# A change to a kernel

A Trainium2 kernel in Tile. Each change is traced through the code before it is run; then its result is given, and at the end why.

## The inputs

From the reference program:

~~~python
D_MODEL = 1024
BATCH = 1
SEQ = 512
DEPTH = 2
CTX_LEN = 256
GRID_W = 64
SSD_D_INNER = 2 * D_MODEL
SSD_HEADDIM = 64
SSD_HEADS = SSD_D_INNER // SSD_HEADDIM
SSD_GROUPS = 8
SSD_HPG = SSD_HEADS // SSD_GROUPS
SSD_STATE = 128
SSD_CONV = 5
SSD_CHUNK = 128
SSD_GN = SSD_GROUPS * SSD_STATE
XBC_WIDTH = SSD_D_INNER + 2 * SSD_GN
POOL_WIDTH = D_MODEL
POOL_WINDOWS = (2, 4, 8, 16)
POOL_GROUP = POOL_WIDTH // len(POOL_WINDOWS)
FFN_HIDDEN = -(-(8 * D_MODEL) // (3 * 256)) * 256
IN_COLS = SSD_D_INNER + XBC_WIDTH + 2 * SSD_HEADS + POOL_WIDTH + 2 * D_MODEL
IN_SPLITS = (SSD_D_INNER,
             SSD_D_INNER + XBC_WIDTH,
             SSD_D_INNER + XBC_WIDTH + 2 * SSD_HEADS,
             SSD_D_INNER + XBC_WIDTH + 2 * SSD_HEADS + POOL_WIDTH)
EPS = 1e-6
kernel_name = "hybrid_ssd_pool_dit_block"
_drawn_inputs = setup_inputs
def setup_inputs(seed: int = 0) -> dict:
    key = jax.random.key(seed)
    ks = jax.random.split(key, 24)
    f32 = jnp.float32
    def nrm(k, shape, scale):
        return jax.random.normal(k, shape, f32) * scale
    H = SSD_HEADS
    dt0 = jnp.exp(jax.random.uniform(ks[10], (DEPTH, 2, H), f32, minval=math.log(1e-3), maxval=math.log(1e-1)))
    return {
        "x": nrm(ks[0], (BATCH, SEQ, D_MODEL), 1.0),
        "c": nrm(ks[1], (BATCH, D_MODEL), 1.0),
        "ctx": nrm(ks[2], (BATCH, CTX_LEN, D_MODEL), 1.0),
        "c_ctx": nrm(ks[3], (D_MODEL,), 1.0),
        "w_ada": nrm(ks[4], (DEPTH, D_MODEL, 6 * D_MODEL), 0.5 * D_MODEL ** -0.5),
        "b_ada": nrm(ks[5], (DEPTH, 6 * D_MODEL), 0.02),
        "g_mix": 1.0 + nrm(ks[6], (DEPTH, D_MODEL), 0.05),
        "w_in": nrm(ks[7], (DEPTH, D_MODEL, IN_COLS), D_MODEL ** -0.5),
        "conv_w": nrm(ks[8], (DEPTH, SSD_CONV, XBC_WIDTH), SSD_CONV ** -0.5),
        "conv_b": nrm(ks[9], (DEPTH, XBC_WIDTH), 0.02),
        "dt_bias": dt0 + jnp.log(-jnp.expm1(-dt0)),
        "a_log": jnp.log(jax.random.uniform(ks[11], (DEPTH, 2, H), f32, minval=1.0, maxval=16.0)),
        "d_skip": 1.0 + nrm(ks[12], (DEPTH, 2, H), 0.05),
        "ssd_norm_w": 1.0 + nrm(ks[13], (DEPTH, SSD_D_INNER), 0.05),
        "w_ssd_out": nrm(ks[14], (DEPTH, SSD_D_INNER, D_MODEL), SSD_D_INNER ** -0.5),
        "pool_w": nrm(ks[15], (DEPTH, len(POOL_WINDOWS), POOL_GROUP, POOL_GROUP), POOL_GROUP ** -0.5),
        "pool_scale": 1.0 + nrm(ks[16], (DEPTH, POOL_WIDTH), 0.1),
        "w_pool_out": nrm(ks[17], (DEPTH, POOL_WIDTH, D_MODEL), POOL_WIDTH ** -0.5),
        "w_out": nrm(ks[18], (DEPTH, D_MODEL, D_MODEL), D_MODEL ** -0.5),
        "g_ffn": 1.0 + nrm(ks[19], (DEPTH, D_MODEL), 0.05),
        "w_gate_up": nrm(ks[20], (DEPTH, D_MODEL, 2 * FFN_HIDDEN), D_MODEL ** -0.5),
        "w_down": nrm(ks[21], (DEPTH, FFN_HIDDEN, D_MODEL), FFN_HIDDEN ** -0.5),
        "g_final": 1.0 + nrm(ks[22], (D_MODEL,), 0.05),
    }
def setup_inputs(seed=0):
    import zlib
    import numpy as np
    out = dict(_drawn_inputs(seed))
    spreads = {}
    factors = {'ctx': 8.0,
     'c_ctx': 6.357,
     'g_mix': 2.716,
     'conv_b': 8.0,
     'd_skip': 8.0,
     'ssd_norm_w': 4.934,
     'pool_scale': 2.696,
     'g_ffn': 2.734}
    for name, (base, spread) in spreads.items():
        noise = np.random.default_rng([zlib.crc32(name.encode()), seed]).standard_normal(out[name].shape)
        drawn = base * np.exp(spread * noise) if base else spread * noise
        out[name] = __import__('jax').numpy.asarray(drawn.astype(out[name].dtype))
    for name, factor in factors.items():
        out[name] = (out[name] * factor).astype(out[name].dtype)
    return out
~~~

## The kernel

This version passes the check below. Parts that the changes do not touch are left out, as marked.

~~~python
from contextlib import ExitStack
import numpy as np
import concourse.bass as bass
import concourse.tile as tile
from concourse import mybir
from concourse._compat import with_exitstack
F32 = mybir.dt.float32
F32R = mybir.dt.float32r
AF = mybir.ActivationFunctionType
ALU = mybir.AluOpType
PSUM = bass.MemoryType.PSUM
DRAM = bass.MemoryType.DRAM
P = 128
LAT, CTX = 512, 256
W = LAT + CTX
KT = 8
CO = 514
CW = CO + CTX
GROUPS = 8
EPS = 1e-6
HID = 2816
HT = HID // P
FPARTS = ((0, 8), (8, 8), (16, 6))
C_GMIX, C_GFFN, C_CW, C_CB, C_D0, C_D1 = 0, 8, 16, 176, 208, 224
C_SW, C_PS, C_BADA, C_DTB, C_ALOG, C_GFIN = 240, 256, 264, 312, 313, 377
NPK = 385
M_ID, M_LE, M_GE, M_GT, M_LT, M_ONE, M_MEAN, M_GMEAN = (i * P for i in range(8))
# ... lines 28 to 30 left out
SLOT = 2600.0
class _W:
    def __init__(self, k, src, n, lo):
        self.k, self.src, self.n, self.lo, self.t = k, src, n, lo, None
    def get(self):
        if self.t is None:
            self.t = self.k.load_w(self.src, self.n, self.lo)
        return self.t
class _K:
    def __init__(self, ctx, tc):
        self.tc, self.nc = tc, tc.nc
        self.uid = 0
        self.side, self.t = [], 0.0
        self.cst = ctx.enter_context(self.pool("cst", 1))
        self.wp = ctx.enter_context(self.pool("wp", 2))
        self.ps = ctx.enter_context(tc.tile_pool(name="ps", bufs=1, space=PSUM))
        self.dr = ctx.enter_context(tc.tile_pool(name="dr", bufs=1, space=DRAM))
    def pool(self, name, bufs, side="left"):
        return self.tc.tile_pool(name=name, bufs=bufs, side=side, reuse_waits="tile")
    def nm(self, s):
        self.uid += 1
        return f"{s}_{self.uid}"
    def tile(self, pool, tag, bufs, shape, dt=F32):
        return pool.tile(shape, dt, tag=tag, bufs=bufs, name=self.nm(tag))
    def psum(self, tag):
        return self.ps.tile([P, 512], F32, tag=tag, bufs={"pl": 2, "py": 2}.get(tag, 1), name=self.nm(tag))
    def dscr(self, name, shape):
        return self.dr.tile(shape, F32, tag=name, name=name)
    def load_w(self, src, n, lo_eng):
        nc = self.nc
        raw = self.tile(self.wp, "raw", 3, [P, 1024])
        nc.sync.dma_start(raw[:, :n], src)
        hi = self.tile(self.wp, "whi", 2, [P, 1024], F32R)
        lo = self.tile(self.wp, "wlo", 2, [P, 1024], F32R)
        nc.scalar.copy(hi[:, :n], raw[:, :n])
        e = nc.vector if lo_eng == "V" else nc.gpsimd
        e.tensor_tensor(lo[:, :n], raw[:, :n], hi[:, :n].bitcast(F32), op=ALU.subtract)
        return hi, lo
    def W(self, src, n=1024, lo="V"):
        return _W(self, src, n, lo)
    def tick(self):
        self.t = 0.0
        for g in list(self.side):
            if next(g, StopIteration) is StopIteration:
                self.side.remove(g)
    def drain(self):
        while self.side:
            self.tick()
    def mm3(self, o, w, off, act, c0, c1, first, last, m=P):
        T = self.nc.tensor
        hi, lo = w.get()
        wh, wl = hi[:, off:off + m], lo[:, off:off + m]
        ah, al = act
        T.matmul(o, wh, ah[:, c0:c1], start=first, stop=False)
        T.matmul(o, wl, ah[:, c0:c1], start=False, stop=False)
        T.matmul(o, wh, al[:, c0:c1], start=False, stop=last)
        self.t += 3 * (c1 - c0) / 2.37
        if self.t >= SLOT:
            self.tick()
    def run(self, items, nxt=None):
        for i, it in enumerate(items):
            it["w"].get()
            n = items[i + 1]["w"] if i + 1 < len(items) else nxt
            if n is not None:
                n.get()
            acts, m = it["acts"], it.get("m", P)
            offs = it.get("offs") or [k * m for k in range(len(acts))]
            for c0, c1 in it["rg"]:
                if c0 >= LAT:
                    o = self.psum("pc")[:m, :c1 - c0]
                else:
                    o = self.psum("pl")[:m, :c1 - c0]
                for k, a in enumerate(acts):
                    self.mm3(o, it["w"], offs[k], a, c0, c1, k == 0, k == len(acts) - 1, m)
                it["ev"](o, c0, c1)
FULL = ((0, LAT), (LAT, W))
LATR = ((0, LAT),)
CTXR = ((LAT, W),)
HALVES = (((0, 256),), ((256, 512),))
@with_exitstack
def tile_hybrid_ssd_pool_dit(ctx, tc, xin, cond, wada, pk, win, wdt, wso, wpw, wpo, wo, wgu, wdn,
                             masks, rcount, out):
    nc = tc.nc
    V, A, G, T = nc.vector, nc.scalar, nc.gpsimd, nc.tensor
    K = _K(ctx, tc)
    ctx.enter_context(tc.manual_schedule(engines={mybir.EngineType.PE}))
    cst = K.cst
    mk = cst.tile([P, 8 * P], F32, name="mk")
    nc.sync.dma_start(mk[:], masks)
    ident = mk[:, M_ID:M_ID + P]
    epst = cst.tile([P, 1], F32, name="epst")
    V.memset(epst[:], EPS)
    cnd = cst.tile([P, KT, 2], F32, name="cnd")
    nc.sync.dma_start(cnd[:], cond)
    scnd = cst.tile([P, KT, 32], F32, name="scnd")
# ... lines 126 to 128 left out
    for l in range(2):
        t = cst.tile([P, NPK], F32, name=f"pk{l}")
        nc.sync.dma_start(t[:], pk[l])
        pks.append(t)
        mods.append(cst.tile([P, 6, KT, 2], F32, name=f"mod{l}"))
        d = cst.tile([P, 16], F32, name=f"dsk{l}")
        G.tensor_tensor(d[:], t[:, C_D0:C_D0 + 16], t[:, C_D1:C_D1 + 16], op=ALU.add)
        dsk.append(d)
        a = cst.tile([P, 64], F32, name=f"aneg{l}")
# ... lines 138 to 141 left out
    def adaln_section(l, s, pool, bufs):
        acc = K.psum("py")[:, :256]
        for k in range(KT):
            for hf in range(2):
                w = K.tile(pool, "wada", bufs, [P, 512])
                c0 = s * 1024 + hf * 512
                nc.sync.dma_start(w[:], wada[l, k * P:(k + 1) * P, c0:c0 + 512])
                for q in range(2):
                    j = 2 * hf + q
                    T.matmul(acc[32 * j:32 * j + 32, :], scnd[:, k, :], w[:, q * 256:(q + 1) * 256],
                             start=k == 0, stop=k == KT - 1, tile_position=(0, 32 * j), skip_group_check=True)
                yield
        row = K.tile(pool, "adarow", 1, [P, 256])
        V.tensor_copy(row[:], acc)
        yield
        tp = K.psum("py")
        for h in range(2):
            T.transpose(tp[:, h * P:(h + 1) * P], row[:, h * P:(h + 1) * P], ident)
        m = mods[l][:, s]
        b = pks[l][:, C_BADA + s * KT:C_BADA + (s + 1) * KT]
        for h in range(2):
            V.tensor_tensor(m[:, h::2, :],
                            tp[:, h * P:(h + 1) * P].rearrange("p (j c) -> p j c", c=32)[:, :, 0:2],
                            b[:, h::2].unsqueeze(2).to_broadcast([P, 4, 2]), op=ALU.add)
        if s in scaled:
            g = pks[l][:, scaled[s]:scaled[s] + KT].unsqueeze(2).to_broadcast([P, KT, 2])
            V.scalar_tensor_tensor(m, m, 1.0, g, op0=ALU.add, op1=ALU.mult)
        yield
    def adaln(secs, pool, bufs):
        for l, s in secs:
            yield from adaln_section(l, s, pool, bufs)
    class Rms:
        def __init__(self, pool, c0, c1):
            self.pool, self.c0, self.c1, self.acc = pool, c0, c1, None
        def add(self, t):
            c0, c1 = self.c0, self.c1
            q = K.tile(self.pool, "tmp", 4, [P, W])
            A.activation(q[:, c0:c1], t[:, c0:c1], AF.Square)
            if self.acc is None:
                self.acc = q
            else:
                G.tensor_tensor(self.acc[:, c0:c1], self.acc[:, c0:c1], q[:, c0:c1], op=ALU.add)
        def fin(self, mask):
            c0, c1 = self.c0, self.c1
            r = K.tile(self.pool, "tmp", 4, [P, W])
            for a in range(c0, c1, 512):
                b = min(c1, a + 512)
                o = K.psum("pcb")[:, :b - a]
                T.matmul(o, mk[:, mask:mask + P], self.acc[:, a:b], start=True, stop=True)
                A.activation(r[:, a:b], o, AF.Ln, bias=epst[:])
            A.activation(r[:, c0:c1], r[:, c0:c1], AF.Exp, scale=-0.5)
            return r
    def norm_apply(rms, xt, acts, l, s, j):
        c0, c1 = rms.c0, rms.c1
        r = rms.fin(M_MEAN)
        for k in range(KT):
            t = K.tile(rms.pool, "tmp", 4, [P, W])
            hi, lo = acts[k]
            sh = mods[l][:, s, k, j:j + 1]
            V.scalar_tensor_tensor(t[:, c0:c1], xt[k][:, c0:c1], mods[l][:, s + 1, k, j:j + 1], r[:, c0:c1],
                                   op0=ALU.mult, op1=ALU.mult)
            A.activation(hi[:, c0:c1], t[:, c0:c1], AF.Identity, bias=sh)
            V.scalar_tensor_tensor(lo[:, c0:c1], t[:, c0:c1], sh, hi[:, c0:c1].bitcast(F32),
                                   op0=ALU.add, op1=ALU.subtract)
    def norm_gen(rms, *a):
        yield
        norm_apply(rms, *a)
    def pairs(pool, n=KT):
        return [(K.tile(pool, "h", 16, [P, W], F32R), K.tile(pool, "h", 16, [P, W], F32R)) for _ in range(n)]
    def split(t, hi, lo, n):
        A.copy(hi[:, :n], t[:, :n])
        V.tensor_tensor(lo[:, :n], t[:, :n], hi[:, :n].bitcast(F32), op=ALU.subtract)
    def pool_path(l, acts, cx, dp, first, nxt):
        n = W if cx else LAT
        rg = FULL if cx else LATR
        mdram, D = [], {}
        with K.pool(f"pp{l}", 2) as pp:
            if cx:
                K.side.append(adaln([(0, 2), (0, 4), (0, 3), (0, 5)], pp, 3))
            us = []
            for i in range(2):
                u = pp.tile([P, 912], F32, tag="pu", name=K.nm("pu"))
# ... lines 224 to 230 left out
            def u_item(i):
                gi = i // 2
                u, ul = us[i % 2]
                def ev(o, c0, c1):
                    if c0 == 0:
                        A.copy(ul[:, :, 8:72], o.rearrange("p (r w) -> p r w", w=64))
                    else:
                        A.copy(u[:, 648:904], o)
                    if c1 == n:
                        fin()
                def fin():
                    if gi not in rcs:
                        rcs[gi] = K.tile(pp, "rc", 2, [P, W])
                        nc.sync.dma_start(rcs[gi][:, :n], rcount[gi:gi + 1, :n].to_broadcast([P, n]))
                    rc = rcs[gi]
                    s = K.tile(pp, "sw", 2, [P, 912])
                    e = 912 if cx else 640
                    V.tensor_tensor(s[:, :e - 1], u[:, :e - 1], u[:, 1:e], op=ALU.add)
                    ln = e - 1
                    for st in range(1, gi + 1):
                        sh = 1 << st
                        ln -= sh
                        G.tensor_tensor(s[:, :ln], s[:, :ln], s[:, sh:sh + ln], op=ALU.add)
                    pm = K.tile(pp, "pm", 2, [P, W])
                    o = 8 - (1 << gi)
                    r3 = lambda t: t[:, :LAT].rearrange("p (r w) -> p r w", w=64)
                    V.tensor_tensor(r3(pm), s[:, :640].rearrange("p (r w) -> p r w", w=80)[:, :, o:o + 64], r3(rc),
                                    op=ALU.mult)
                    V.tensor_tensor(r3(pm), r3(pm), ul[:, :, 8:72], op=ALU.subtract)
                    if cx:
                        V.tensor_tensor(pm[:, LAT:], s[:, 640 + o:640 + o + CTX], rc[:, LAT:], op=ALU.mult)
                        V.tensor_tensor(pm[:, LAT:], pm[:, LAT:], u[:, 648:904], op=ALU.subtract)
                    pms[i] = (K.tile(pp, "pq", 20, [P, W], F32R), K.tile(pp, "pq", 20, [P, W], F32R))
                    split(pm, *pms[i], n)
                return dict(w=first if i == 0 and first else K.W(win[l, 48 + i]), acts=acts, rg=rg, ev=ev)
            pww = {}
            def pw_item(gi, ct):
# ... lines 268 to 272 left out
                def ev(o, c0, c1):
                    if c0 == 0:
                        qs[qi] = (K.tile(pp, "pq", 20, [P, W], F32R), K.tile(pp, "pq", 20, [P, W], F32R),
                                  K.tile(pp, "pm", 2, [P, W]))
                    hi, lo, t = qs[qi]
                    A.activation(t[:, c0:c1], o, AF.Copy, scale=pks[l][:, C_PS + qi:C_PS + qi + 1])
                    if c1 == n:
                        split(t, hi, lo, n)
                return dict(w=pww[r], acts=[pms[2 * gi], pms[2 * gi + 1]], offs=[base, base + P], rg=rg, ev=ev)
            def gp_item(c):
                def ev(o, c0, c1):
                    if c0 == 0:
                        ths[c] = K.tile(pp, "th", 3, [P, W])
                    A.activation(ths[c][:, c0:c1], o, AF.Tanh, scale=0.5)
                return dict(w=K.W(win[l, 64 + c]), acts=acts, rg=rg, ev=ev)
            def po_item(c):
                def ev(o, c0, c1):
                    th = ths[c]
                    V.scalar_tensor_tensor(th[:, c0:c1], th[:, c0:c1], 1.0, o, op0=ALU.add, op1=ALU.mult)
                    if c1 == n:
                        d = K.dscr(f"m{c}", [P, W])
                        nc.sync.dma_start(d[:, :n], th[:, :n])
                        mdram.append(d)
                return dict(w=K.W(wpo[l, c]), acts=[qs[k][:2] for k in range(KT)], rg=rg, ev=ev)
            def dt_item():
                def ev(o, c0, c1):
                    if c0 == 0:
                        D["tp"] = tc.tile_pool(name=f"dtmp{l}", bufs=1, reuse_waits="tile")
                        D["tpp"] = D["tp"].__enter__()
                        D["raw"] = D["tpp"].tile([64, W], F32, name=K.nm("dtraw"))
                    A.activation(D["raw"][:, c0:c1], o, AF.Identity, bias=pks[l][:64, C_DTB:C_DTB + 1])
                return dict(w=K.W(wdt[l], 512), acts=acts, m=64, rg=FULL, ev=ev)
# ... lines 305 to 319 left out
    def dt_gen(l, D, dp):
        tp = D["tpp"]
        raw = D["raw"]
# ... lines 323 to 326 left out
        v = tp.tile([P, 384], F32, name=K.nm("dtv"))
        V.tensor_copy(v[:], t[:, :384])
        e = tp.tile([P, 384], F32, name=K.nm("dte"))
# ... lines 330 to 332 left out
        q = tp.tile([P, 384], F32, name=K.nm("dtq"))
# ... lines 334 to 336 left out
        dt = dp.tile([P, 6, 64], F32, name=K.nm("dt"))
        V.scalar_tensor_tensor(dt[:].rearrange("p a b -> p (a b)"), v[:], 0.0, q[:], op0=ALU.max, op1=ALU.add)
        da = tp.tile([P, 2, 6, 32], F32, name=K.nm("da"))
# ... lines 340 to 343 left out
        for _ in range(5):
# ... lines 345 to 349 left out
        aj = dp.tile([P, 6, 64], F32, name=K.nm("aj"))
# ... lines 351 to 354 left out
        dec = dp.tile([P, 2, 6, 32], F32, name=K.nm("dec"))
# ... lines 356 to 359 left out
        wend = dp.tile([P, 6, 64], F32, name=K.nm("wend"))
# ... lines 361 to 367 left out
        ar = tp.tile([64, W], F32, name=K.nm("ar"))
# ... lines 369 to 374 left out
        V.tensor_copy(ar[:, LAT:], t2[:64, :CTX])
        A.activation(er[:], ar[:], AF.Exp)
        nc.sync.dma_start(arow[:].rearrange("c r t -> r c t"), ar[:].rearrange("r (c t) -> r c t", t=P))
        nc.sync.dma_start(erow[:], er[:])
        D.update(dt=dt, aj=aj, dec=dec, wend=wend, arow=arow, erow=erow)
    def ssd_gen(l, g, cvs, z, D, pool, yndram):
        full = l == 0
        n = W if full else LAT
        x, B, C = (cvs["x0"], cvs["x1"]), cvs["B"], cvs["C"]
        h0 = 4 * g
        off = lambda c: P * c if c < 4 else CO + P * (c - 4)
        tok, cs, wts, dst = {}, {}, {}, {}
        order = (4, 5, 0, 1, 2, 3)
        eorder = order if full else order[2:]
        y = []
        bank = {}
        dirs = {3: (1,), 0: (0,)}
        def s1(c):
            o = off(c)
            tr = K.psum("ptr")
            for i, s in enumerate((x[0], x[1], B)):
                T.transpose(tr[:, i * P:(i + 1) * P], s[:, o:o + P], ident)
            tk = K.tile(pool, "tok", 6, [P, 384])
            A.copy(tk[:], tr[:, :384])
            tok[c] = tk
            xw = K.tile(pool, "xw", 2, [P, 2, 4, 64])
            ds = dirs.get(c, (0, 1))
            d0, nd = ds[0], len(ds)
            G.tensor_tensor(xw[:, d0:d0 + nd],
                            tk[:, :256].rearrange("p (h q) -> p h q", h=4).unsqueeze(1).to_broadcast([P, nd, 4, 64]),
                            D["wend"][:, c, :].rearrange("p (d h) -> p d h", d=2)[:, d0:d0 + nd, h0:h0 + 4]
                            .unsqueeze(3).to_broadcast([P, nd, 4, 64]), op=ALU.mult)
            cs[c] = xw
        def step(d, dst_, src, c):
            t = K.tile(pool, "sct", 2, [P, 256])
            G.tensor_tensor(t[:].rearrange("p (h q) -> p h q", h=4),
                            cs[src][:, d, :].rearrange("p (h q) -> p h q", h=4),
                            D["dec"][:, d, c, h0:h0 + 4].unsqueeze(2).to_broadcast([P, 4, 64]), op=ALU.mult)
            V.tensor_tensor(cs[dst_][:, d, :], cs[dst_][:, d, :], t[:], op=ALU.add)
        def s2(c):
            ds = dirs.get(c, (0, 1))
            c0, c1 = ds[0] * 256, (ds[-1] + 1) * 256
            xw = cs[c]
            st = K.psum("pst")
            T.matmul(st[:, c0:c1], tok[c][:, 256:384], xw[:].rearrange("p d h q -> p (d h q)")[:, c0:c1],
                     start=True, stop=True)
            s_ = K.tile(pool, "cs", 6, [P, 2, 256])
            A.copy(s_[:].rearrange("p d q -> p (d q)")[:, c0:c1], st[:, c0:c1])
            cs[c] = s_
            if c == 5:
                step(0, 5, 4, 5)
                step(1, 4, 5, 4)
            elif c in (0, 1, 2):
                step(0, c, 5 if c == 0 else c - 1, c)
            elif c == 3:
                for b in (3, 2, 1):
                    step(1, b, 4 if b == 3 else b + 1, b)
        def cb(c):
            o = off(c)
            ab = K.tile(pool, "ab", 3, [P, 2, 4, P])
            for d in range(2):
                r0 = d * 32 + h0
                nc.sync.dma_start(ab[:, d], D["arow"][c:c + 1, r0:r0 + 4, :].to_broadcast([P, 4, P]))
            ajv = D["aj"][:, c, :].rearrange("p (d h) -> p d h", d=2)[:, :, h0:h0 + 4]
            G.tensor_tensor(ab[:], ab[:], ajv.unsqueeze(3).to_broadcast([P, 2, 4, P]), op=ALU.subtract)
            abf = ab[:].rearrange("p d h i -> p d (h i)")
            V.tensor_tensor(abf[:, 0], abf[:, 0], abf[:, 1], op=ALU.min)
            A.activation(abf[:, 0], abf[:, 0], AF.Exp)
            tr = K.psum("pcb")
            T.matmul(tr[:, :P], B[:, o:o + P], C[:, o:o + P], start=True, stop=True)
            cm = K.tile(pool, "cbm", 2, [P, 2, P])
            V.tensor_tensor(cm[:], tr[:, :P].unsqueeze(1).to_broadcast([P, 2, P]),
                            mk[:, M_LE:M_LE + 2 * P].rearrange("p (a b) -> p a b", a=2), op=ALU.mult)
            wt = K.tile(pool, "wt", 3, [P, 4, P])
            for h in range(4):
                A.activation(wt[:, h], cm[:, 0], AF.Copy, scale=D["dt"][:, c, h0 + h:h0 + h + 1])
            for h in range(4):
                V.scalar_tensor_tensor(wt[:, h], cm[:, 1], D["dt"][:, c, 32 + h0 + h:33 + h0 + h],
                                       wt[:, h], op0=ALU.mult, op1=ALU.add)
            V.tensor_tensor(wt[:], wt[:], ab[:, 0], op=ALU.mult)
            wts[c] = wt
        def intra(c):
            if c == 4:
                bank["c"] = K.psum("py")
            if c == 0:
                bank[0], bank[1] = K.psum("py"), K.psum("py")
            for pr in range(2):
                o = (bank[pr][:, c * P:(c + 1) * P] if c < 4 else
                     bank["c"][:, pr * 256 + (c - 4) * P:pr * 256 + (c - 3) * P])
                for q in range(2):
                    h = 2 * pr + q
                    T.matmul(o[q * 64:(q + 1) * 64, :], tok[c][:, h * 64:(h + 1) * 64],
                             wts[c][:, h], start=True, stop=True, tile_position=(0, 64 * q), skip_group_check=True)
            if c in (3, 5):
                for pr in range(2):
                    if len(y) < 2:
                        y.append(K.tile(pool, "y", 2, [P, W]))
# ... lines 472 to 479 left out
        def inter(pr, d):
            ea = K.tile(pool, "ea", 2, [P, W])
            for q in range(2):
                r = d * 32 + h0 + 2 * pr + q
                nc.sync.dma_start(ea[q * 64:(q + 1) * 64, :n], D["erow"][r:r + 1, :n].to_broadcast([64, n]))
            yb = K.psum("py")
            for c in range(4):
                T.matmul(yb[:, c * P:(c + 1) * P], cs[sin[d][c]][:, d, pr * P:(pr + 1) * P],
                         C[:, c * P:(c + 1) * P], start=True, stop=True)
            V.tensor_tensor(ea[:, :LAT], ea[:, :LAT], yb[:], op=ALU.mult)
            G.tensor_tensor(y[pr][:, :LAT], y[pr][:, :LAT], ea[:, :LAT], op=ALU.add)
            if full:
                c = 5 if d == 0 else 4
                yb = K.psum("pcb")
                T.matmul(yb[:, :P], cs[sin[d][c]][:, d, pr * P:(pr + 1) * P],
                         C[:, off(c):off(c) + P], start=True, stop=True)
                V.tensor_tensor(ea[:, c * P:(c + 1) * P], ea[:, c * P:(c + 1) * P], yb[:, :P], op=ALU.mult)
                G.tensor_tensor(y[pr][:, c * P:(c + 1) * P], y[pr][:, c * P:(c + 1) * P],
                                ea[:, c * P:(c + 1) * P], op=ALU.add)
        lag = 3
        nE = len(eorder)
        sh = 0 if full else 2
        for t in range(3 + sh + nE + lag):
            if t < 6:
                s1(order[t])
            if 2 <= t < 8:
                s2(order[t - 2])
            i = t - 2 - sh
            if 0 <= i < nE:
                cb(eorder[i])
            i -= lag
            if 0 <= i < nE:
                intra(eorder[i])
            yield
        for pr in range(2):
            for d in range(2):
                inter(pr, d)
                yield
        rms = Rms(pool, 0, n)
        for pr in range(2):
            V.tensor_tensor(y[pr][:, :n], y[pr][:, :n], z[pr][:, :n], op=ALU.mult)
            rms.add(y[pr])
        yield
        yield
        r = rms.fin(M_GMEAN)
        for pr in range(2):
            i = 2 * g + pr
            V.scalar_tensor_tensor(y[pr][:, :n], y[pr][:, :n], pks[l][:, C_SW + i:C_SW + i + 1], r[:, :n],
                                   op0=ALU.mult, op1=ALU.mult)
            hi, lo = K.tile(pool, "yr", 2, [P, W], F32R), K.tile(pool, "yr", 2, [P, W], F32R)
            split(y[pr], hi, lo, n)
            dh, dl = K.dscr(f"ynh{i}", [P, W]), K.dscr(f"ynl{i}", [P, W])
            nc.sync.dma_start(dh[:, :n], hi[:, :n].bitcast(F32))
            nc.sync.dma_start(dl[:, :n], lo[:, :n].bitcast(F32))
            yndram.append((dh, dl))
    def final_gen(rms, xt):
        yield
        r = rms.fin(M_MEAN)
        c0, c1 = rms.c0, rms.c1
        for k in range(KT):
            V.scalar_tensor_tensor(xt[k][:, c0:c1], xt[k][:, c0:c1], pks[1][:, C_GFIN + k:C_GFIN + k + 1],
                                   r[:, c0:c1], op0=ALU.mult, op1=ALU.mult)
            nc.sync.dma_start(out[k * P:(k + 1) * P, c0:c1], xt[k][:, c0:c1])
    xd = [K.dscr(f"xs{k}", [P, W]) for k in range(KT)]
    def x_tiles(pool):
        return [K.tile(pool, "x", 8, [P, W]) for _ in range(KT)]
    hpool = K.pool("h0", 16, "right")
    hp = hpool.__enter__()
    h1 = pairs(hp)
    with K.pool("s0", 2) as sp:
        ada = adaln([(0, 1), (0, 0)], sp, 16)
        for _ in ada:
            pass
        xt = x_tiles(sp)
        rl, rc_ = Rms(sp, 0, LAT), Rms(sp, LAT, W)
        for k in range(KT):
            nc.sync.dma_start(xt[k][:], xin[k * P:(k + 1) * P, :])
        for k in range(KT):
            rl.add(xt[k])
        norm_apply(rl, xt, h1, 0, 0, 0)
        for k in range(KT):
            rc_.add(xt[k])
        norm_apply(rc_, xt, h1, 0, 0, 1)
    first = None
    for l in range(2):
        cx = l == 0
        n = W if cx else LAT
        rg = FULL if cx else LATR
        with K.pool(f"dp{l}", 1) as dp:
            w0 = K.W(win[l, 16 + 16])
            mdram, D = pool_path(l, h1, cx, dp, first, w0)
            gdram, yndram = [], []
            with K.pool(f"sd{l}", 2) as sd:
                ups = []
                for i in range(2):
                    u = sd.tile([P, 774], F32, tag="up", bufs=2, name=K.nm("up"))
                    for c0 in (0, 514, 772):
                        G.memset(u[:, c0:c0 + 2], 0.0)
                    ups.append(u)
                cnt = [0]
                def conv_item(ci, key, out_, w=None, lo="V"):
                    r = FULL if (cx or key != "C") else LATR
                    def ev(o, c0, c1):
                        if c0 == 0:
                            out_["u"] = ups[cnt[0] % 2]
                            cnt[0] += 1
                        u = out_["u"]
                        A.copy(u[:, 2:514] if c0 == 0 else u[:, 516:772], o)
                        if c1 != r[-1][1]:
                            return
                        e = CW if len(r) == 2 else LAT
                        t = K.tile(sd, "cv", 7, [P, CW])
                        cw = lambda i: pks[l][:, C_CW + i * 32 + ci:C_CW + i * 32 + ci + 1]
                        G.tensor_scalar(t[:, :e], u[:, 2:2 + e], cw(2), pks[l][:, C_CB + ci:C_CB + ci + 1],
                                        op0=ALU.mult, op1=ALU.add)
                        for i in (0, 1, 3, 4):
                            V.scalar_tensor_tensor(t[:, :e], u[:, i:i + e], cw(i), t[:, :e],
                                                   op0=ALU.mult, op1=ALU.add)
                        A.activation(t[:, :e], t[:, :e], AF.Silu)
                        out_[key] = t
                    return dict(w=w or K.W(win[l, 16 + ci], lo=lo), acts=h1, rg=r, ev=ev)
                def z_item(ci, zs):
                    def ev(o, c0, c1):
                        if c0 == 0:
                            zs.append(K.tile(sd, "z", 2, [P, W]))
                        A.activation(zs[-1][:, c0:c1], o, AF.Silu)
                    return dict(w=K.W(win[l, ci], lo="G"), acts=h1, rg=rg, ev=ev)
                def gate_item(c):
                    st = {}
                    def ev(o, c0, c1):
                        if c0 == 0:
                            st["t"] = K.tile(sd, "tmp", 4, [P, W])
                        A.activation(st["t"][:, c0:c1], o, AF.Tanh, scale=0.5)
                        if c1 == n:
                            d = K.dscr(f"g{c}", [P, W])
                            nc.sync.dma_start(d[:, :n], st["t"][:, :n])
                            gdram.append(d)
                    return dict(w=K.W(win[l, 56 + c]), acts=h1, rg=rg, ev=ev)
                def a_items(g, o, w=None):
                    return [conv_item(16 + g, "B", o, w), conv_item(2 * g, "x0", o, lo="G"),
                            conv_item(2 * g + 1, "x1", o), conv_item(24 + g, "C", o, lo="G")]
                cur = {}
                its = [a_items(0, cur, w0)]
                outs = [cur]
                zs = [[] for _ in range(GROUPS)]
                for g in range(GROUPS):
                    o = {}
                    outs.append(o)
                    its.append((a_items(g + 1, o) if g + 1 < GROUPS else []) +
                               [z_item(2 * g + i, zs[g]) for i in range(2)] +
                               ([gate_item(c) for c in range(KT)] if g + 1 == GROUPS else []))
                wn = K.W(wso[l, 0, 0])
                for j, it in enumerate(its):
                    if j > 0:
                        K.side.append(ssd_gen(l, j - 1, outs[j - 1], zs[j - 1], D, sd, yndram))
                    K.run(it, its[j + 1][0]["w"] if j + 1 < len(its) else wn)
                K.drain()
        qpool = K.pool(f"q{l}", 16, "left" if l == 0 else "right")
        qp = qpool.__enter__()
        with K.pool(f"ff{l}", 2) as sp:
            def loadyn(pool, i0):
                r = pairs(pool)
                for c0, c1 in rg:
                    for i in range(8):
                        for j in range(2):
                            nc.sync.dma_start(r[i][j][:, c0:c1].bitcast(F32), yndram[i0 + i][j][:, c0:c1])
                return r
# ... lines 647 to 649 left out
            def so0_item(c, w=None):
                def ev(o, c0, c1):
                    if c0 == 0:
                        p1[c] = K.tile(sp, "x", 8, [P, W])
                    A.copy(p1[c][:, c0:c1], o)
                return dict(w=w or K.W(wso[l, c, 0]), acts=yn0, rg=rg, ev=ev)
            merged = []
            def so1_item(c):
                def ev(o, c0, c1):
                    V.tensor_tensor(p1[c][:, c0:c1], p1[c][:, c0:c1], o, op=ALU.add)
                    if c1 < n:
                        return
                    th = K.tile(sp, "th", 2, [P, W])
                    nc.sync.dma_start(th[:, :n], gdram[c][:, :n])
                    m = K.tile(sp, "mt", 2, [P, W])
                    nc.sync.dma_start(m[:, :n], mdram[c][:, :n])
                    V.scalar_tensor_tensor(th[:, :n], th[:, :n], 1.0, p1[c][:, :n], op0=ALU.add, op1=ALU.mult)
                    G.tensor_tensor(th[:, :n], th[:, :n], m[:, :n], op=ALU.add)
                    hi, lo = pairs(hp, 1)[0]
                    A.activation(hi[:, :n], th[:, :n], AF.Copy, scale=0.5)
                    V.scalar_tensor_tensor(lo[:, :n], th[:, :n], 0.5, hi[:, :n].bitcast(F32),
                                           op0=ALU.mult, op1=ALU.subtract)
                    merged.append((hi, lo))
                return dict(w=K.W(wso[l, c, 1]), acts=yn1, rg=rg, ev=ev)
            xt = []
            def resid(c, s, o, c0, c1):
                j = 0 if c0 < LAT else 1
                V.scalar_tensor_tensor(xt[c][:, c0:c1], o, mods[l][:, s, c, j:j + 1], xt[c][:, c0:c1],
                                       op0=ALU.mult, op1=ALU.add)
            def wo_item(c, r, rms, w=None):
                def ev(o, c0, c1):
                    resid(c, 2, o, c0, c1)
                    rms.add(xt[c])
                return dict(w=w or K.W(wo[l, c]), acts=merged, rg=r, ev=ev)
            splits = (LATR, CTXR) if cx else HALVES
            nw = K.W(wo[l, 0])
            K.run([so0_item(c, wn if c == 0 else None) for c in range(KT)] + [so1_item(c) for c in range(KT)], nw)
            for k in range(KT):
                xt.append(K.tile(sp, "x", 8, [P, W]))
                nc.sync.dma_start(xt[k][:, :n], xin[k * P:(k + 1) * P, :n] if l == 0 else xd[k][:, :n])
            h2 = pairs(qp)
            rmss = [Rms(sp, *r[0]) for r in splits]
            gw0 = K.W(wgu[l, 0])
            for i, r in enumerate(splits):
                nw2 = K.W(wo[l, 0]) if i == 0 else gw0
                K.run([wo_item(c, r, rmss[i], nw if c == 0 else None) for c in range(KT)], nw2)
                nw = nw2
                K.side.append(norm_gen(rmss[i], xt, h2, l, 3, 0 if r[0][0] < LAT else 1))
            if l == 0:
                K.side.append(adaln([(1, s) for s in (1, 0, 2, 4, 3, 5)], sp, 3))
            gus, act = {}, {}
            def gu_items(i, r, w=None):
                def ev_a(o, c0, c1):
                    if c0 == r[0][0]:
                        gus[i] = K.tile(sp, "th", 2, [P, W])
                    A.activation(gus[i][:, c0:c1], o, AF.Silu)
                def ev_b(o, c0, c1):
                    sa = gus[i]
                    if i not in act:
                        act[i] = pairs(hp, 1)[0]
                    hi, lo = act[i]
                    V.tensor_tensor(sa[:, c0:c1], sa[:, c0:c1], o, op=ALU.mult)
                    if c1 == r[-1][1]:
                        a, b = r[0][0], c1
                        A.copy(hi[:, a:b], sa[:, a:b])
                        V.tensor_tensor(lo[:, a:b], sa[:, a:b], hi[:, a:b].bitcast(F32), op=ALU.subtract)
                return [dict(w=w or K.W(wgu[l, i]), acts=h2, rg=r, ev=ev_a),
                        dict(w=K.W(wgu[l, HT + i]), acts=h2, rg=r, ev=ev_b)]
            def dn_item(p, c, r, rms):
                f0, fn = FPARTS[p]
                def ev(o, c0, c1):
                    resid(c, 5, o, c0, c1)
                    if rms:
                        rms.add(xt[c])
                return dict(w=K.W(wdn[l, c, :, f0 * P:(f0 + fn) * P], fn * P),
                            acts=[act[k] for k in range(f0, f0 + fn)], rg=r, ev=ev)
            for p, (f0, fn) in enumerate(FPARTS):
                its = []
                i0 = f0
                if p == 0:
                    for j, r in enumerate(splits):
                        for i in range(2):
                            its += gu_items(i, r, gw0 if i == 0 and j == 0 else None)
                    i0 = 2
                for i in range(i0, f0 + fn):
                    its += gu_items(i, rg)
                K.run(its)
                if p < 2:
                    K.run([dn_item(p, c, rg, None) for c in range(KT)])
                else:
                    rmss = [Rms(sp, *r[0]) for r in splits]
                    if l == 0:
                        h1 = pairs(qp)
                        first = K.W(win[1, 48])
                    for i, r in enumerate(splits):
                        K.run([dn_item(p, c, r, rmss[i]) for c in range(KT)], first if l == 0 and i == 1 else None)
                        if l == 0:
                            K.side.append(norm_gen(rmss[i], xt, h1, 1, 0, i))
                        else:
                            K.side.append(final_gen(rmss[i], xt))
                        if i == 0 and l == 0:
                            for k in range(KT):
                                nc.sync.dma_start(xd[k][:, :LAT], xt[k][:, :LAT])
                    K.drain()
        hpool.__exit__(None, None, None)
        hpool, hp = qpool, qp
    hpool.__exit__(None, None, None)
_ORDER = ["xin", "cond", "wada", "pk", "win", "wdt", "wso", "wpw", "wpo", "wo", "wgu", "wdn", "masks", "rcount"]
def _tiles(w):
    k, n = w.shape
    return np.ascontiguousarray(w.reshape(k // P, P, n // P, P).transpose(2, 1, 0, 3).reshape(n // P, P, k))
def _pc(v):
    return v.reshape(-1, P).T
def _pack(i):
# ... lines 764 to 774 left out
        for d, c0 in enumerate((C_D0, C_D1)):
# ... lines 776 to 790 left out
    f["wo"] = np.stack([_tiles(i["w_out"][l]) for l in range(2)])
    f["wgu"] = np.stack([_tiles(i["w_gate_up"][l]) for l in range(2)])
    f["wdn"] = np.stack([_tiles(i["w_down"][l]) for l in range(2)])
# ... lines 794 to 798 left out
    for gi, kk in enumerate((2, 4, 8, 16)):
        for c0, reps, ln in ((0, 8, 64), (LAT, 1, CTX)):
            t = np.arange(ln)
            cnt = np.clip(t + kk // 2, 0, ln) - np.clip(t - kk // 2, 0, ln)
            rc[gi, c0:c0 + reps * ln] = np.tile(1.0 / cnt, reps)
    f["rcount"] = rc
    return {k: np.ascontiguousarray(v) for k, v in f.items()}
def kernel(**inputs):
# ... lines 807 to 811 left out
    for name in _ORDER:
        a = packed[name]
        arrays[f"in_{name}"] = a
        args.append(nc.dram_tensor(f"in_{name}", a.shape, mybir.dt.from_np(a.dtype), kind="ExternalInput").ap())
    args.append(nc.dram_tensor("out_0", (1024, LAT), F32, kind="ExternalOutput").ap())
# ... lines 817 to 822 left out
~~~

## The check

Each version is built for the chip and then run in the instruction-level simulator with its race detector on. The run must end, and the outputs must be finite and agree with the reference within bounds. A version can fail by a data race, a semaphore race, a deadlock, NaN or inf, wrong values, a read of memory that it has not written, or a refusal by the build. The simulator fills memory that was never written with NaN and refuses most reads of bytes that still belong to an earlier tile. Tile gives a tile its slot at its first write; tiles of one tag take their slots in the order in which the code first writes them, while other ready work may be reordered; a deadlock over slots is found when the kernel is built. The race detector takes semaphore waits and drains, with what follows from them, as order. Queue order serves between TensorE's matmuls and transposes, except in the row-tile case below; on another engine it does not order a compute instruction's write after an earlier compute instruction's read, whatever the distance. It also counts as data races, when nothing orders them, two engines on one PSUM bank and 32-partition quadrant, reads included; two matmuls from different row tiles of one tiling mode into one bank and quadrant; and two Pool instructions in which different Q7 cores both read or both write the same 16 partitions, the cores being counted from each operand's start partition. A wait on an engine's compute instruction covers its earlier compute instructions. Most reads of SBUF or PSUM bytes last written under another tensor's name are refused, padding included.

## Change 1, to the kernel above

~~~diff
--- before.py
+++ after.py
@@ -62,9 +62,10 @@
         nc.sync.dma_start(raw[:, :n], src)
         hi = self.tile(self.wp, "whi", 2, [P, 1024], F32R)
         lo = self.tile(self.wp, "wlo", 2, [P, 1024], F32R)
-        nc.scalar.copy(hi[:, :n], raw[:, :n])
-        e = nc.vector if lo_eng == "V" else nc.gpsimd
-        e.tensor_tensor(lo[:, :n], raw[:, :n], hi[:, :n].bitcast(F32), op=ALU.subtract)
+        with self.tc.high_priority():
+            nc.scalar.copy(hi[:, :n], raw[:, :n])
+            e = nc.vector if lo_eng == "V" else nc.gpsimd
+            e.tensor_tensor(lo[:, :n], raw[:, :n], hi[:, :n].bitcast(F32), op=ALU.subtract)
         return hi, lo
     def W(self, src, n=1024, lo="V"):
         return _W(self, src, n, lo)
@@ -171,8 +172,9 @@
         for l, s in secs:
             yield from adaln_section(l, s, pool, bufs)
     class Rms:
-        def __init__(self, pool, c0, c1):
-            self.pool, self.c0, self.c1, self.acc = pool, c0, c1, None
+        def __init__(self, pool, c0, c1, eng=V):
+            self.pool, self.c0, self.c1, self.acc, self.eng = pool, c0, c1, None, eng
+            self.r = None
         def add(self, t):
             c0, c1 = self.c0, self.c1
             q = K.tile(self.pool, "tmp", 4, [P, W])
@@ -180,20 +182,27 @@
             if self.acc is None:
                 self.acc = q
             else:
-                G.tensor_tensor(self.acc[:, c0:c1], self.acc[:, c0:c1], q[:, c0:c1], op=ALU.add)
-        def fin(self, mask):
+                self.eng.tensor_tensor(self.acc[:, c0:c1], self.acc[:, c0:c1], q[:, c0:c1], op=ALU.add)
+        def fin(self, mask, early=False):
             c0, c1 = self.c0, self.c1
             r = K.tile(self.pool, "tmp", 4, [P, W])
+            self.r = r
             for a in range(c0, c1, 512):
                 b = min(c1, a + 512)
                 o = K.psum("pcb")[:, :b - a]
                 T.matmul(o, mk[:, mask:mask + P], self.acc[:, a:b], start=True, stop=True)
-                A.activation(r[:, a:b], o, AF.Ln, bias=epst[:])
-            A.activation(r[:, c0:c1], r[:, c0:c1], AF.Exp, scale=-0.5)
-            return r
+                ld = A.preload_act_table_set("natural_log_exp_and_others")
+                tc.keep_in_program_order(ld)
+                with tc.issue_after(ld.ins):
+                    A.activation(r[:, a:b], o, AF.Ln, bias=epst[:])
+                A.activation(r[:, a:b], r[:, a:b], AF.Exp, scale=-0.5)
+                yield
     def norm_apply(rms, xt, acts, l, s, j):
         c0, c1 = rms.c0, rms.c1
-        r = rms.fin(M_MEAN)
+        if rms.r is None:
+            for _ in rms.fin(M_MEAN):
+                pass
+        r = rms.r
         for k in range(KT):
             t = K.tile(rms.pool, "tmp", 4, [P, W])
             hi, lo = acts[k]
@@ -394,8 +403,12 @@
             tr = K.psum("ptr")
             for i, s in enumerate((x[0], x[1], B)):
                 T.transpose(tr[:, i * P:(i + 1) * P], s[:, o:o + P], ident)
-            tk = K.tile(pool, "tok", 6, [P, 384])
-            A.copy(tk[:], tr[:, :384])
+            f = full or c < 4
+            if f:
+                T.matmul(tr[:, 384:512], B[:, o:o + P], C[:, o:o + P], start=True, stop=True)
+            e = 512 if f else 384
+            tk = K.tile(pool, "tok", 6, [P, 512])
+            A.copy(tk[:, :e], tr[:, :e])
             tok[c] = tk
             xw = K.tile(pool, "xw", 2, [P, 2, 4, 64])
             ds = dirs.get(c, (0, 1))
@@ -430,7 +443,6 @@
                 for b in (3, 2, 1):
                     step(1, b, 4 if b == 3 else b + 1, b)
         def cb(c):
-            o = off(c)
             ab = K.tile(pool, "ab", 3, [P, 2, 4, P])
             for d in range(2):
                 r0 = d * 32 + h0
@@ -440,10 +452,8 @@
             abf = ab[:].rearrange("p d h i -> p d (h i)")
             V.tensor_tensor(abf[:, 0], abf[:, 0], abf[:, 1], op=ALU.min)
             A.activation(abf[:, 0], abf[:, 0], AF.Exp)
-            tr = K.psum("pcb")
-            T.matmul(tr[:, :P], B[:, o:o + P], C[:, o:o + P], start=True, stop=True)
             cm = K.tile(pool, "cbm", 2, [P, 2, P])
-            V.tensor_tensor(cm[:], tr[:, :P].unsqueeze(1).to_broadcast([P, 2, P]),
+            G.tensor_tensor(cm[:], tok[c][:, 384:512].unsqueeze(1).to_broadcast([P, 2, P]),
                             mk[:, M_LE:M_LE + 2 * P].rearrange("p (a b) -> p a b", a=2), op=ALU.mult)
             wt = K.tile(pool, "wt", 3, [P, 4, P])
             for h in range(4):
@@ -499,12 +509,12 @@
         lag = 3
         nE = len(eorder)
         sh = 0 if full else 2
-        for t in range(3 + sh + nE + lag):
+        for t in range(max(8, 1 + sh + nE + lag)):
             if t < 6:
                 s1(order[t])
             if 2 <= t < 8:
                 s2(order[t - 2])
-            i = t - 2 - sh
+            i = t - 1 - sh
             if 0 <= i < nE:
                 cb(eorder[i])
             i -= lag
@@ -515,13 +525,16 @@
             for d in range(2):
                 inter(pr, d)
                 yield
-        rms = Rms(pool, 0, n)
+        rms = Rms(pool, 0, n, G)
+        while len(z) < 3:
+            yield
         for pr in range(2):
             V.tensor_tensor(y[pr][:, :n], y[pr][:, :n], z[pr][:, :n], op=ALU.mult)
             rms.add(y[pr])
         yield
         yield
-        r = rms.fin(M_GMEAN)
+        yield from rms.fin(M_GMEAN)
+        r = rms.r
         for pr in range(2):
             i = 2 * g + pr
             V.scalar_tensor_tensor(y[pr][:, :n], y[pr][:, :n], pks[l][:, C_SW + i:C_SW + i + 1], r[:, :n],
@@ -534,7 +547,9 @@
             yndram.append((dh, dl))
     def final_gen(rms, xt):
         yield
-        r = rms.fin(M_MEAN)
+        for _ in rms.fin(M_MEAN):
+            pass
+        r = rms.r
         c0, c1 = rms.c0, rms.c1
         for k in range(KT):
             V.scalar_tensor_tensor(xt[k][:, c0:c1], xt[k][:, c0:c1], pks[1][:, C_GFIN + k:C_GFIN + k + 1],
@@ -547,18 +562,19 @@
     hp = hpool.__enter__()
     h1 = pairs(hp)
     with K.pool("s0", 2) as sp:
-        ada = adaln([(0, 1), (0, 0)], sp, 16)
-        for _ in ada:
-            pass
         xt = x_tiles(sp)
         rl, rc_ = Rms(sp, 0, LAT), Rms(sp, LAT, W)
         for k in range(KT):
             nc.sync.dma_start(xt[k][:], xin[k * P:(k + 1) * P, :])
-        for k in range(KT):
-            rl.add(xt[k])
+        for r_ in (rl, rc_):
+            for k in range(KT):
+                r_.add(xt[k])
+        for r_ in (rl, rc_):
+            for _ in r_.fin(M_MEAN):
+                pass
+        for _ in adaln([(0, 1), (0, 0)], sp, 16):
+            pass
         norm_apply(rl, xt, h1, 0, 0, 0)
-        for k in range(KT):
-            rc_.add(xt[k])
         norm_apply(rc_, xt, h1, 0, 0, 1)
     first = None
     for l in range(2):
@@ -603,6 +619,8 @@
                         if c0 == 0:
                             zs.append(K.tile(sd, "z", 2, [P, W]))
                         A.activation(zs[-1][:, c0:c1], o, AF.Silu)
+                        if c1 == n and len(zs) == 2:
+                            zs.append(True)
                     return dict(w=K.W(win[l, ci], lo="G"), acts=h1, rg=rg, ev=ev)
                 def gate_item(c):
                     st = {}
@@ -616,8 +634,8 @@
                             gdram.append(d)
                     return dict(w=K.W(win[l, 56 + c]), acts=h1, rg=rg, ev=ev)
                 def a_items(g, o, w=None):
-                    return [conv_item(16 + g, "B", o, w), conv_item(2 * g, "x0", o, lo="G"),
-                            conv_item(2 * g + 1, "x1", o), conv_item(24 + g, "C", o, lo="G")]
+                    return [conv_item(16 + g, "B", o, w), conv_item(24 + g, "C", o, lo="G"),
+                            conv_item(2 * g, "x0", o), conv_item(2 * g + 1, "x1", o, lo="G")]
                 cur = {}
                 its = [a_items(0, cur, w0)]
                 outs = [cur]
@@ -680,7 +698,7 @@
                 def ev(o, c0, c1):
                     resid(c, 2, o, c0, c1)
                     rms.add(xt[c])
-                return dict(w=w or K.W(wo[l, c]), acts=merged, rg=r, ev=ev)
+                return dict(w=w or K.W(wo[l, c], lo="V" if r is splits[0] else "G"), acts=merged, rg=r, ev=ev)
             splits = (LATR, CTXR) if cx else HALVES
             nw = K.W(wo[l, 0])
             K.run([so0_item(c, wn if c == 0 else None) for c in range(KT)] + [so1_item(c) for c in range(KT)], nw)
@@ -689,16 +707,16 @@
                 nc.sync.dma_start(xt[k][:, :n], xin[k * P:(k + 1) * P, :n] if l == 0 else xd[k][:, :n])
             h2 = pairs(qp)
             rmss = [Rms(sp, *r[0]) for r in splits]
-            gw0 = K.W(wgu[l, 0])
+            gw0 = K.W(wgu[l, 0], lo="G")
             for i, r in enumerate(splits):
-                nw2 = K.W(wo[l, 0]) if i == 0 else gw0
+                nw2 = K.W(wo[l, 0], lo="G") if i == 0 else gw0
                 K.run([wo_item(c, r, rmss[i], nw if c == 0 else None) for c in range(KT)], nw2)
                 nw = nw2
                 K.side.append(norm_gen(rmss[i], xt, h2, l, 3, 0 if r[0][0] < LAT else 1))
             if l == 0:
                 K.side.append(adaln([(1, s) for s in (1, 0, 2, 4, 3, 5)], sp, 3))
             gus, act = {}, {}
-            def gu_items(i, r, w=None):
+            def gu_items(i, r, w=None, lo="V"):
                 def ev_a(o, c0, c1):
                     if c0 == r[0][0]:
                         gus[i] = K.tile(sp, "th", 2, [P, W])
@@ -713,15 +731,15 @@
                         a, b = r[0][0], c1
                         A.copy(hi[:, a:b], sa[:, a:b])
                         V.tensor_tensor(lo[:, a:b], sa[:, a:b], hi[:, a:b].bitcast(F32), op=ALU.subtract)
-                return [dict(w=w or K.W(wgu[l, i]), acts=h2, rg=r, ev=ev_a),
-                        dict(w=K.W(wgu[l, HT + i]), acts=h2, rg=r, ev=ev_b)]
+                return [dict(w=w or K.W(wgu[l, i], lo=lo), acts=h2, rg=r, ev=ev_a),
+                        dict(w=K.W(wgu[l, HT + i], lo=lo), acts=h2, rg=r, ev=ev_b)]
             def dn_item(p, c, r, rms):
                 f0, fn = FPARTS[p]
                 def ev(o, c0, c1):
                     resid(c, 5, o, c0, c1)
                     if rms:
                         rms.add(xt[c])
-                return dict(w=K.W(wdn[l, c, :, f0 * P:(f0 + fn) * P], fn * P),
+                return dict(w=K.W(wdn[l, c, :, f0 * P:(f0 + fn) * P], fn * P, "G" if r is splits[1] else "V"),
                             acts=[act[k] for k in range(f0, f0 + fn)], rg=r, ev=ev)
             for p, (f0, fn) in enumerate(FPARTS):
                 its = []
@@ -729,7 +747,7 @@
                 if p == 0:
                     for j, r in enumerate(splits):
                         for i in range(2):
-                            its += gu_items(i, r, gw0 if i == 0 and j == 0 else None)
+                            its += gu_items(i, r, gw0 if i == 0 and j == 0 else None, "G")
                     i0 = 2
                 for i in range(i0, f0 + fn):
                     its += gu_items(i, rg)
~~~

### Trace

1. The hunks, in order.
- `load_w`: the split goes under `high_priority`; tags raw(3), whi(2), wlo(2).
- `Rms`: the add engine defaults to V; `fin` becomes a generator with a table preload and Exp per 512-column piece; tag tmp(4), PSUM pcb.
- `norm_apply` reuses `rms.r`.
- `s1`: B·C matmul into `tr[:, 384:512]` (ptr); tok grows to 512 columns.
- `cb`: the pcb matmul goes; `cm` is made on G from `tok[c][:, 384:512]`.
- The ssd loop gets a new range, and `cb` runs one trip earlier.
- `ssd_gen` spins on `len(z) < 3`, then uses `yield from rms.fin`.
- `final_gen` drains `fin`.
- s0: both Rms are summed and finished before adaln; tmp(4) in `sp`.
- `z_item` appends a marker.
- `a_items` order becomes B, C, x0, x1; tag cv(7).
- Several `lo=` engine choices in the ff phase.

2. Does tmp in s0 fit four slots? Every tile comes from `K.tile(self.pool, "tmp", 4, [P, W])`.
- `rl.add`, k=0: q becomes `rl.acc` (slot 1). k=1..7: each q is read once by the V add and freed.
- `rc_.add`, k=0: `rc_.acc` takes slot 2. Its later q tiles rotate through slots 3 and 4.
- `rl.fin`: r_l is first written by the Ln and takes slot 3. The one matmul (a=0, b=512) is the last reader of `rl.acc`, so slot 1 frees.
- `rc_.fin`: a=512, b=768; r_c takes a free slot, and `rc_.acc` frees after its matmul.
- `norm_apply(rl, ...)`: r_l and r_c are live, so eight t tiles rotate through two slots. Each is read by one activation and one V op that need no later tmp tile.
The peak is at most four, and every waiting tile has an earlier one whose readers can finish. The slot is given at first write from the free ones, so no cycle forms.

3. Does PE order in s0 block? The two pcb matmuls now precede adaln. They need the x DMAs, Square and V adds, none of which needs adaln. pcb has one buffer: the second matmul waits for the first Ln, whose r_l slot is free by step 2. The Ln reads `o` after the matmul that writes `[:, :b - a]`, the same columns.

4. tmp in ff. Two accumulators live while split 1 runs and `norm_gen` of split 0 fires: acc1, r0, and two rotating slots for q and t once acc0 is released by its matmul. With V doing the adds, a q needs only the ScalarE Square and an earlier-written accumulator. `rms.r` is None on entry because each `rmss` list is freshly built, so `fin` runs there. r is written on `[c0:c1]` and read on the same range.

5. The new matmul in ptr. `tr` is [128, 512] fp32, one 2 KiB bank; transposes fill columns 0..384 and the matmul 384..512. Does `start=True` destroy the transposes? The Trainium skill, PSUM — Partial Sum Buffer, states that a first matmul clears the written-bits of the bank and not the data. Nothing accumulates afterwards, so the transposed values remain. All four instructions use the full 128 rows, so no row-tile pair arises. `A.copy(tk[:, :e], tr[:, :e])` is the only reader and covers only written columns: e=512 with the matmul, 384 without.

6. Does `cb` read unwritten tok columns? Layer 0: `full` is true, all six chunks have 384..512 written. Layer 1: `eorder = order[2:]` = (0,1,2,3), all with `c < 4`, so f is true. For c=4,5 in layer 1 the matmul is skipped, which matters since C is written only on `[:LAT]` (`r = LATR` for key "C"). For c=3 the slice is C[:, 384:512], inside. The G op has SBUF operands only, all starting at partition 0 over 128 partitions, so each Q7 core keeps its own sixteen.

7. The loop by hand. Layer 0: sh=0, nE=6, range(max(8, 10)) = 0..9.
- t=0: s1(4); i=-1.
- t=1: s1(5), cb(4).
- t=4: s1(2), s2(0), cb(1) with i=3, intra(eorder[0]=4).
- t=6: s2(2), cb(3) with i=5, intra(0).
- t=7: s2(3), intra(1). t=9: i=8-3=5, intra(3), the last one.
Layer 1: sh=2, nE=4, range(10). cb(0) at t=3 after s1(0) at t=2; cb(3) at t=6; intra(0) at t=6; intra(3) at t=9 with i=6-3=3. All chunks are reached, and s2 ends at t=7.

8. wt has 3 slots and lag is 3. At t=4 the fourth `cb` writes wt while the first three are live; intra(4) follows in the same trip and needs wts[4] and tok[4] only. `cb` no longer holds a PE instruction, so nothing on PE ahead of intra waits for the fourth wt. Its first write is a ScalarE Copy that gets its slot once those matmuls end. intra's evacuation lines are left out. tok holds six tiles in six slots; xw(2): s1 at t=2 writes the third xw, freed by s2(4) in that trip, whose matmul needs only tok[4] and the first xw.

9. cv(7) with the new order. Group g holds four tiles; group g+1 writes B', C', x0' into the three free slots, and x1' needs a release. B is now last read in s1 at t=5; x0, x1 are read up to the intra stage, C up to `inter`. Ticks: per item in layer 0, each latent `mm3` adds 648, a tick on the fifth; 8×648 plus 8×324 = 7776 gives about 2.7 ticks per item, about 10 before x1' is evacuated. In layer 1, three full items and one of 5184 give a similar count, above 6. So s1's last PE reads of B stand before x1's evacuation in PE order, and the slot is freed.

10. Generator timing. ssd_gen needs 10+4 ticks to reach the z wait. `z` gets its third entry only at `c1 == n and len(zs) == 2`, after the second tile's last Silu; `zs[-1]` is never used after the marker. The spin ends during or after `K.run`, since the z items lie in that run. The tail needs 2 yields plus 2 (layer 0) or 1 (layer 1) from `fin`, so it spills into the next run beside the next generator. Is y(2) overrun? The next group first writes y at intra(5), t=5 (layer 0), or intra(3), t=9; the tail ends within about four ticks, and `tick` steps the older generator first. z(2) is read before the next z items, four items later. Across a `fin` yield pcb is already read by the Ln, and `inter` of the next group comes later. In the last group, rms takes acc, q, r from tmp beside gate tiles that each leave by DMA.

11. Space and engines. tok grows 6×128×4 = 3072 bytes per partition; the total cannot be formed, as dt_gen and pool_path are partly left out. The `lo="G"` subtraction reads raw and hi in SBUF and writes the wlo tile on `[:n]`, legal for GpSimd. `r is splits[1]` is false for `rg`, giving "V". The Trainium skill, ScalarE: Activation LUTs, lists a set holding both exp and ln under the preloaded name. On `high_priority`, `preload_act_table_set` and `keep_in_program_order` the Trainium skill does not say; tile dependencies remain.

12. Weighing. No printed line yields a certain fault. The riskiest new access is `tok[c][:, 384:512]` in `cb`, closed by `f = full or c < 4` with `eorder`. Possible but unshown: a slot cycle under the raised priority or the full tmp tag, then a refusal for 3 KiB more SBUF. The forecast is a pass.

Verdict before the run: it passes the check (chance of passing: 66 in 100).

### Result

The version passed the check.

## Why change 1 passed

A near version read memory that it had not written, or went out of bounds:

~~~text
RuntimeError: Attempt to read data for sbuf tensor z_544_3466 (id: 433) accessed memory that's potentially conflicting with
  - th_364_2145 (line 54, id: 308)
~~~

From that version to this one:

~~~diff
--- before.py
+++ after.py
@@ -193,6 +193,6 @@
                 T.matmul(o, mk[:, mask:mask + P], self.acc[:, a:b], start=True, stop=True)
                 ld = A.preload_act_table_set("natural_log_exp_and_others")
-                pass
-                if True:
+                tc.keep_in_program_order(ld)
+                with tc.issue_after(ld.ins):
                     A.activation(r[:, a:b], o, AF.Ln, bias=epst[:])
                 A.activation(r[:, a:b], r[:, a:b], AF.Exp, scale=-0.5)
@@ -527,4 +527,6 @@
                 yield
         rms = Rms(pool, 0, n, G)
+        while len(z) < 3:
+            yield
         for pr in range(2):
             V.tensor_tensor(y[pr][:, :n], y[pr][:, :n], z[pr][:, :n], op=ALU.mult)
@@ -618,4 +620,6 @@
                             zs.append(K.tile(sd, "z", 2, [P, W]))
                         A.activation(zs[-1][:, c0:c1], o, AF.Silu)
+                        if c1 == n and len(zs) == 2:
+                            zs.append(True)
                     return dict(w=K.W(win[l, ci], lo="G"), acts=h1, rg=rg, ev=ev)
                 def gate_item(c):
~~~

The weakest place is the read of `z` in `ssd_gen`. It runs beside the `K.run` whose later items write those tiles, and advances only on ticks. The change cuts the loop from 12 trips to 10, so the multiply moves from tick 17 to tick 15.

In layer 0 a tick falls on the fifth latent `mm3` (5 × 648 ≥ 2600) or after enough 324 steps. Carrying `self.t` along, the items give 2, 3, 2, 3, 2, 3 ticks. The starting carry comes from left-out lines; the only other phase (3, 2, 3, 2, 3, 2) would put tick 15 before `z[1]` exists, which is not the fault reported. Tick 15 falls in the context range of the second z item. There `z[1]` exists, but its columns 512 to 768 have had no Silu yet. The passing kernel was protected by tick 17, which lies after both z items.

The other hunk of the diff orders the table load before the Ln and touches no `z` tile. The near version has no wait, so `V.tensor_tensor(y[pr][:, :n], y[pr][:, :n], z[pr][:, :n], ...)` read those columns. The message names `z_544_3466` against `th_364_2145`, likely the `pool_path` tile that held these bytes before.

The rule comes from the code and the check: a read traced before its write is not ordered after it, and most reads of bytes of an earlier tile are refused. `while len(z) < 3: yield` holds the read until `zs.append(True)`, which follows the last Silu. Behaviour on the chip: not run.

The trace in hindsight. Step 10 decided it: the marker and the spin place the z read after the last Silu. It did not count that tick 15 lands inside the second z item. Its "about four ticks" for the tail is short: the tail ends on tick 5 of the next run in layer 0 and on tick 5 or 6 in layer 1, still before the next group's first write of y on tick 6 and tick 10. Step 12 named the read of `tok[c][:, 384:512]` as the riskiest access; the near version failed at the read of `z`.

Step 9 is false in one number. "about 2.7 ticks per item" is 2.5 (2, 3, 2, 3), because `tick` resets `self.t`. For layer 1, "a similar count, above 6" holds: three full items and one latent item give 9 or 10 ticks, by the carry. The release of B still holds.

Step 8 rested on intra's left-out lines. Step 11 left the space total unformed and the three calls unexplained. The pass settles its doubts on SBUF space and slot cycles for this build.

To carry over. When a change shortens a side generator that is stepped by ticks, count the tick on which each read of a main-loop tile is traced. Check that every column range was written before it, or that an explicit marker holds the read.
